# A change to a kernel

A Trainium2 kernel in raw Bass. Each change is traced through the code before it is run; then its result is given, and at the end why.

## The inputs

From the reference program:

~~~python
D_MODEL = 1024
BATCH = 1
SEQ = 512
DEPTH = 2
DEC_BATCH = 8
DEC_SEQ = 4
PAST_LEN = 2048
PAGE_SIZE = 128
N_MIXERS = 2
N_ATTN_LAYERS = (DEPTH + 1) // 2
N_CONV_LAYERS = DEPTH // 2
HEAD_DIM = 64
N_HEADS = D_MODEL // HEAD_DIM
N_KV_HEADS = 4
GQA_GROUP = N_HEADS // N_KV_HEADS
WINDOW = 128
BLOCK = WINDOW
WIN_BUF = min(WINDOW, PAST_LEN)
CONV_WIDTH = 31
D_CONV = D_MODEL
N_GROUPS = 4
EXPERTS_PER_GROUP = 8
N_EXPERTS = N_GROUPS * EXPERTS_PER_GROUP
TOP_K_IN_GROUP = 2
D_EXPERT = D_MODEL // 4
EPS = 1e-6
NEG_INF = -1e30
kernel_name = 'hybrid_swa_sink_conformer_hmoe_step'
_drawn_inputs = setup_inputs
def setup_inputs(seed: int = 0) -> dict:
    key = jax.random.key(seed)
    ks = jax.random.split(key, 32)
    f32 = jnp.float32
    def nrm(k, shape, scale):
        return jax.random.normal(k, shape, f32) * scale
    qkv_out = (N_HEADS + 2 * N_KV_HEADS) * HEAD_DIM
    return {
        'x_prompt': nrm(ks[0], (BATCH, SEQ, D_MODEL), 1.0),
        'x_sample': nrm(ks[1], (DEC_BATCH, DEC_SEQ, D_MODEL), 1.0),
        'cache_k': nrm(ks[2], (N_ATTN_LAYERS, DEC_BATCH, WIN_BUF, N_KV_HEADS, HEAD_DIM), 1.0),
        'cache_v': nrm(ks[3], (N_ATTN_LAYERS, DEC_BATCH, WIN_BUF, N_KV_HEADS, HEAD_DIM), 1.0),
        'state_conv': nrm(ks[4], (N_CONV_LAYERS, DEC_BATCH, CONV_WIDTH - 1, D_CONV), 1.0),
        'w_qkv': nrm(ks[5], (N_ATTN_LAYERS, D_MODEL, qkv_out), D_MODEL ** -0.5),
        'w_o': nrm(ks[6], (N_ATTN_LAYERS, N_HEADS * HEAD_DIM, D_MODEL), (N_HEADS * HEAD_DIM) ** -0.5),
        'attn_sinks': nrm(ks[7], (N_ATTN_LAYERS, N_HEADS), 0.5),
        'w_pw1': nrm(ks[8], (N_CONV_LAYERS, D_MODEL, 2 * D_CONV), D_MODEL ** -0.5),
        'b_pw1': nrm(ks[9], (N_CONV_LAYERS, 2 * D_CONV), 0.02),
        'w_dw': nrm(ks[10], (N_CONV_LAYERS, CONV_WIDTH, D_CONV), CONV_WIDTH ** -0.5),
        'b_dw': nrm(ks[11], (N_CONV_LAYERS, D_CONV), 0.02),
        'conv_ln_g': 1.0 + nrm(ks[12], (N_CONV_LAYERS, D_CONV), 0.02),
        'conv_ln_b': nrm(ks[13], (N_CONV_LAYERS, D_CONV), 0.02),
        'w_pw2': nrm(ks[14], (N_CONV_LAYERS, D_CONV, D_MODEL), D_CONV ** -0.5),
        'b_pw2': nrm(ks[15], (N_CONV_LAYERS, D_MODEL), 0.02),
        'norm_mix_g': 1.0 + nrm(ks[16], (DEPTH, D_MODEL), 0.02),
        'norm_ffn_g': 1.0 + nrm(ks[17], (DEPTH, D_MODEL), 0.02),
        'w_group_router': nrm(ks[18], (DEPTH, D_MODEL, N_GROUPS), D_MODEL ** -0.5),
        'b_group_router': nrm(ks[19], (DEPTH, N_GROUPS), 0.01),
        'w_expert_router': nrm(ks[20], (DEPTH, D_MODEL, N_EXPERTS), D_MODEL ** -0.5),
        'b_expert_router': nrm(ks[21], (DEPTH, N_EXPERTS), 0.01),
        'w_gate': nrm(ks[22], (DEPTH, N_EXPERTS, D_MODEL, D_EXPERT), D_MODEL ** -0.5),
        'w_up': nrm(ks[23], (DEPTH, N_EXPERTS, D_MODEL, D_EXPERT), D_MODEL ** -0.5),
        'w_down': nrm(ks[24], (DEPTH, N_EXPERTS, D_EXPERT, D_MODEL), D_EXPERT ** -0.5),
        'final_norm_g': 1.0 + nrm(ks[25], (D_MODEL,), 0.02),
    }
def setup_inputs(seed=0):
    import zlib
    import numpy as np
    out = dict(_drawn_inputs(seed))
    spreads = {}
    factors = {}
    for name, (base, spread) in spreads.items():
        noise = np.random.default_rng([zlib.crc32(name.encode()), seed]).standard_normal(out[name].shape)
        drawn = base * np.exp(spread * noise) if base else spread * noise
        out[name] = jnp.asarray(drawn.astype(out[name].dtype))
    for name, factor in factors.items():
        out[name] = (out[name] * factor).astype(out[name].dtype)
    return out
~~~

## The kernel

This version passes the check below. Parts that the changes do not touch are left out, as marked.

~~~python
from contextlib import ExitStack
import numpy as np
import concourse.bass as bass
from concourse import mybir
from concourse.alu_op_type import AluOpType as ALU
F32 = mybir.dt.float32
I32 = mybir.dt.int32
U32 = mybir.dt.uint32
ACT = mybir.ActivationFunctionType
AX_X = mybir.AxisListType.X
ds = bass.ds
P = 128
D = 1024
KT = D // P
NP, NB, NQ = 512, 8, 4
NS = NB * NQ
T = NP + NS
TH = T // 2
NT = 5
H, HKV, DH = 16, 4, 64
G4 = H // HKV
# ... lines 22 to 25 left out
UW = HIST + NP + NB * SEG
# ... lines 27 to 31 left out
PAIRS = 2 * T
# ... lines 33 to 36 left out
RING = 3
V_MIX, V_FFN, V_BA, V_BG, V_BDW, V_LNG, V_LNB, V_BPW2, V_DW = 0, 2, 4, 5, 6, 7, 8, 9, 10
NV = V_DW + CW
PE_TAPS = 3
ACT_TAPS = 8
def rows_of(t):
    return P if t < 4 else NS
class Steps:
    def __init__(self, eng, sem, start=0):
        self.eng, self.sem, self.start, self.n = eng, sem, start, 0
# ... lines 47 to 61 left out
def hybrid_step(nc, x_prompt, x_sample, cache_k, cache_v, state_conv, w_qkv, w_o, attn_sinks,
# ... lines 63 to 70 left out
    def sem(name):
        in_use.append(nc.alloc_semaphore(name))
        return in_use[-1]
# ... lines 74 to 77 left out
    with ctx:
        ps = ctx.enter_context(nc.psum_tensor("ps", [P, 8, 512], F32))
        x_T = sb("x_T", [P, KT, T])
        h_T = sb("h_T", [P, KT, T])
        ring = sb("ring", [P, RING, 6144])
        wring = sb("wring", [P, 2, KT, P])
        areaA = sb("areaA", [P, KT * T])
        areaB = sb("areaB", [P, KT * UW])
        areaC = sb("areaC", [P, KT * T])
        areaS = sb("areaS", [P, 5120])
        ident = sb("ident", [P, P])
        ones = sb("ones", [P, P])
        before = sb("before", [P, P])
# ... lines 91 to 96 left out
        pair_rows = nc.dram_tensor("pair_rows", [PAIRS, D], F32, kind="Internal").ap()
        h_flat = h_T[:, :, :].rearrange("p k t -> p (k t)")
        q_T = areaA[:, :].rearrange("p (k t) -> p k t", t=T)
        c_T = q_T
# ... lines 101 to 105 left out
        sink8, sink_row = areaB[:, 4096:4112], small[0:1, 16:32]
        scratch = ring[:, :, :].rearrange("p s n -> p (s n)")
        s_key_rows = scratch[:, 0:2048].rearrange("p (b n) -> p b n", b=NB)
# ... lines 109 to 113 left out
        s_pick, s_sink_col, s_row = scratch[0:H, 7680:7808], small[0:H, 32:33], small[:, 34:36]
        s_sink8 = small[:, 36:37]
        half = lambda a: a.rearrange("p (c t) -> p c t", c=2)
        x_prompt2 = x_prompt.rearrange("b t d -> (b t) d")
        x_sample2 = x_sample.rearrange("b t d -> (b t) d")
# ... lines 119 to 124 stand in the diff
        def load_gateup(sp, l, e, s):
            sp.dma_start(ring_gate(s), w_gate[l, e].rearrange("(k p) f -> p k f", p=P)).then_inc(gateup_landed[l][s], 16)
# ... lines 127 to 132 stand in the diff
            landed = [sem(f"x_landed{t}") for t in range(NT)]
            vals_landed = sem("vals_landed")
            const_step = sem("const_step")
            turned = sem("x_turned")
            copied = sem("x_copied")
            with nc.Block() as block:
                @block.sync
                def _(sp):
# ... lines 141 to 146 stand in the diff
                    rows = [(V_MIX, norm_mix_g), (V_FFN, norm_ffn_g), (V_BA, b_pw1.rearrange("l (a n) -> (l a) n", a=2)),
                            (V_BDW, b_dw), (V_LNG, conv_ln_g), (V_LNB, conv_ln_b), (V_BPW2, b_pw2), (V_DW, w_dw[0])]
                    for at, src in rows:
                        act.dma_start(vals[at:at + src.shape[0], :], src).then_inc(vals_landed, 16)
# ... lines 151 to 180 left out
                def _(v):
                    v.wait_ge(turned, 1)
                    v.tensor_copy(chan[:, :, :].rearrange("p k n -> p (k n)"), ps[:, 7, 0:KT * NV]).then_inc(copied, 1)
                    for t in range(NT):
                        r, b = rows_of(t), 2 * (t % 3)
                        v.wait_ge(turned, t + 2)
                        v.tensor_copy(x_T[:, :, t * P:t * P + r],
                                      ps[:, b:b + 2, :].rearrange("p b (k t) -> p (b k) t", t=P)[:, :, 0:r]).then_inc(copied, 1)
        def norm_stage(name, gain):
            sq = areaS[:, 0:2 * T].rearrange("p (b t) -> p b t", b=2)
            rstd = areaS[:, 2 * T:3 * T]
            squared, used = sem(name + "_squared"), sem(name + "_used")
            rooted, step = sem(name + "_rooted"), sem(name + "_step")
            out = sem(name + "_out")
            with nc.Block() as block:
                @block.scalar
                def _(act):
                    for k in range(KT):
                        if k >= 2:
                            act.wait_ge(used, k - 1)
                        nc.scalar.activation(sq[:, k % 2, :], x_T[:, k, :], ACT.Square).then_inc(squared, 1)
                    act.wait_ge(used, KT)
                    nc.scalar.activation(half(rstd), ps[:, 0:2, 0:TH], ACT.Sqrt, scale=1.0 / D,
                                         bias=eps_col).then_inc(rooted, 1)
                @block.tensor
                def _(pe):
                    for k in range(KT):
                        pe.wait_ge(squared, k + 1)
                        for c in range(2):
                            mm = pe.matmul(ps[:, c, 0:TH], ones[:, :], sq[:, k % 2, c * TH:(c + 1) * TH],
                                           start=(k == 0), stop=(k == KT - 1))
                        mm.then_inc(used, 1)
                @block.vector
                def _(v):
                    s = Steps(v, step)
                    v.wait_ge(rooted, 1)
                    s.link(v.reciprocal(rstd, rstd))
                    for k in range(KT):
                        v.scalar_tensor_tensor(h_T[:, k, :], x_T[:, k, :], chan[:, k, gain:gain + 1], rstd,
                                               ALU.mult, ALU.mult).then_inc(out, 1)
                    v.wait_ge(out, KT)
        def matmul_block(pe, s, operand):
            for k in range(KT):
                for c in range(2):
# ... lines 225 to 237 stand in the diff
            tables, masks = sem("alibi_step"), sem("sample_mask_step")
            keys_turned, keys_kept = sem("keys_turned"), sem("keys_kept")
            dist = areaC[:, 0:256]
            s_dist = areaC[:, 256:256 + NK]
# ... lines 242 to 249 left out
            pick_dram = nc.inline_tensor(pick, "head_pick").ap()
            row_dram = nc.inline_tensor(row_vals, "row_values").ap()
            with nc.Block() as block:
                @block.gpsimd
                def _(gp):
# ... lines 255 to 274 left out
                    d.link(gp.tensor_copy(s_bias[:, :, WIN:NK], s_dist[:, WIN:NK].unsqueeze(1).to_broadcast([P, NB, NS])))
# ... lines 276 to 280 left out
                    d.link(gp.tensor_scalar(s_bias, s_bias, s_row[:, 1:2], None, ALU.mult))
# ... lines 282 to 304 stand in the diff
                    pe.wait_ge(v_landed, 16)
                    for t in range(NT):
                        r, b = rows_of(t), 4 + t % 4
                        if t >= 4:
                            pe.wait_ge(v_kept, t - 3)
                        for k in range(KT):
                            mm = pe.matmul(ps[0:r, b, 0:256], h_T[:, k, t * P:t * P + r], w_v[:, k, :],
# ... lines 312 to 318 stand in the diff
                    for b in range(NB):
                        for m in range(2):
                            n = 2 * b + m
                            mm = pe.transpose(ps[:, 4 + n // 4, (n % 4) * P:(n % 4 + 1) * P],
                                              s_key_rows[:, b, m * P:(m + 1) * P], ident[:, :])
# ... lines 324 to 330 stand in the diff
                def _(act):
                    act.wait_ge(keys_turned, 1)
                    nc.scalar.activation(s_keys_T.rearrange("p b m s -> p (b m s)"),
                                         ps[:, 4:8, :].rearrange("p c n -> p (c n)"), ACT.Copy).then_inc(keys_kept, 1)
                    with act.Fori(0, 4) as n:
                        act.wait_ge(projected[0], n + 1)
                        nc.scalar.activation(half(q_T[:, ds(2 * n, 1), :].rearrange("p k t -> p (k t)")),
                                             ps[:, 0:2, 0:TH], ACT.Copy).then_inc(kept[0], 1)
                    act.wait_ge(projected[0], 5)
                    nc.scalar.activation(half(k_T[:, 0, :]), ps[:, 0:2, 0:TH], ACT.Copy).then_inc(kept[0], 1)
                    act.wait_ge(keys_kept, 1)
                @block.vector
                def _(v):
                    for t in range(NT):
                        r, b = rows_of(t), 4 + t % 4
                        v.wait_ge(v_projected, t + 1)
                        v.tensor_copy(v_rows[0:r, t, :], ps[0:r, b, 0:256]).then_inc(v_kept, 1)
                    with v.Fori(0, 4) as n:
                        v.wait_ge(projected[1], n + 1)
                        v.tensor_copy(half(q_T[:, ds(2 * n + 1, 1), :].rearrange("p k t -> p (k t)")),
                                      ps[:, 2:4, 0:TH]).then_inc(kept[1], 1)
                    v.wait_ge(projected[1], 5)
                    v.tensor_copy(half(k_T[:, 1, :]), ps[:, 2:4, 0:TH]).then_inc(kept[1], 1)
        def prompt_attention_stage():
# ... lines 355 to 363 left out
            mixed, sunk, normed = sem("mixed"), sem("sunk"), sem("normed")
# ... lines 365 to 370 left out
            turned = ps[:, 4:6, :].rearrange("p c (h s) -> p (c h) s", s=P)
# ... lines 372 to 558 left out
        def sample_attention_stage():
# ... lines 560 to 568 left out
            turned, kept, mixed = sem("sample_turned"), sem("sample_kept"), sem("sample_mixed")
# ... lines 570 to 573 left out
            with nc.Block() as block:
                @block.sync
                def _(sp):
                    for new, old in ((k_sample, cache_k), (v_sample, cache_v)):
                        sp.dma_start(new[0, :, 0:WIN - NQ].rearrange("b s g d -> b s (g d)"),
                                     old[0, :, NQ:WIN].rearrange("b s g d -> b s (g d)")).then_inc(kv_stored, 16)
                    sp.dma_start(v_prompt[0, 0].rearrange("s g d -> s (g d)"), v_rows[:, 3, :]).then_inc(kv_stored, 16)
# ... lines 581 to 586 stand in the diff
                        sp.dma_start(k_sample[0, b, WIN - NQ:WIN].rearrange("s g d -> s (g d)"),
                                     ks_out[NQ * b:NQ * b + NQ, :]).then_inc(kv_stored, 16)
                @block.tensor
                def _(pe):
                    for g in range(HKV):
                        lo, m = DH * (g % 2), g // 2
# ... lines 593 to 623 left out
                def _(act):
                    act.wait_ge(shifted, 2)
                    nc.scalar.activation(probs, probs, ACT.Exp, scale=0.125).then_inc(exped, 1)
                    nc.scalar.activation(gap, gap, ACT.Exp, scale=0.125).then_inc(exped, 1)
                    act.wait_ge(turned, 1)
                    nc.scalar.activation(p_T.rearrange("p b r -> p (b r)"), ps[:, 0:2, :].rearrange("p c n -> p (c n)"),
                                         ACT.Copy).then_inc(kept, 1)
                @block.vector
                def _(v):
# ... lines 633 to 653 left out
                    for a in range(2):
                        v.tensor_copy(o_twice[:, :, a, :], ps[:, 4, :].rearrange("p (b d) -> p b d", d=DH)).then_inc(o_ready, 1)
                    v.wait_ge(o_turned, 1)
                    spread = ps[:, 6:8, :].rearrange("p c (b r) -> p (c b) r", r=P)
                    for g in range(HKV):
                        for a in range(2):
                            first = 32 * g + 16 * (g // 2) + NQ * a
                            for i in range(2):
                                src = spread[DH * a:DH * a + DH, :, first + 8 * i:first + 8 * i + NQ]
                                dst = o_T[DH * a:DH * a + DH, 2 * g + i, NP:T].rearrange("p (b t) -> p b t", t=NQ)
                                v.tensor_copy(dst, src).then_inc(o_kept, 1)
                    v.wait_ge(o_kept, 16)
        def project_back_stage(name, w, operand, offset, l, rows_stored, stores):
# ... lines 667 to 673 stand in the diff
            route_landed[l] = sem(f"route_weights_landed{l}")
# ... lines 675 to 682 stand in the diff
                    sp.dma_start(b_col[NG:NR], b_expert_router[l:l + 1, :].rearrange("l g -> g l")).then_inc(route_landed[l], 16)
                    with sp.Fori(1, 4) as n:
                        for s in range(2):
                            sp.wait_ge(projected[s], n)
                            sp.dma_start(wring[:, s], columns(w, (2 * n + s) * P)).then_inc(landed[s], 16)
# ... lines 688 to 692 left out
                def _(pe):
                    def sums(k, s, first, last):
                        pe.wait_ge(squared, k + 1)
# ... lines 696 to 714 left out
                def _(v):
                    with v.Fori(0, 4) as n:
                        for s in range(2):
                            v.wait_ge(projected[s], n + 1)
                            xs = half(x_T[:, ds(2 * n + s, 1), :].rearrange("p k t -> p (k t)"))
                            off = 0.0 if offset is None else \
                                chan[:, ds(2 * n + s, 1), offset:offset + 1].rearrange("p k n -> p (k n)")
                            v.scalar_tensor_tensor(xs, ps[:, 2 * s:2 * s + 2, 0:TH], off, xs,
                                                   ALU.add, ALU.add).then_inc(added[s], 1)
                @block.scalar
                def _(act):
                    def square(n, first):
                        for s in range(2):
                            act.wait_ge(added[s], n + 1)
                            if not first:
                                act.wait_ge(summed, 2 * n + s - 1)
                            nc.scalar.activation(sq[:, s, :], x_T[:, ds(2 * n + s, 1), :].rearrange("p k t -> p (k t)"),
                                                 ACT.Square).then_inc(squared, 1)
# ... lines 733 to 735 left out
        def conv_stage():
            u_T = areaB[:, :].rearrange("p (k n) -> p k n", k=KT)
            u_seg = u_T[:, :, HIST + NP:UW].rearrange("p k (b n) -> p k b n", b=NB)
            state_rows = areaS[0:4 * HIST, 0:2048].rearrange("p (i n) -> p i n", i=2)
            sig = areaS[:, 2048:2048 + T]
            prod = areaS[:, 2592:2592 + NS * CW].rearrange("p (r w) -> p r w", w=CW)
# ... lines 742 to 748 stand in the diff
            product_ready, product_added = sem("product_ready"), sem("product_added")
            hist_copied, u_part = sem("hist_copied"), sem("u_part")
            tap_step, seg_step = sem("tap_step"), sem("seg_step")
            stored = sem("conv_stored")
            products = areaC[:, 0:2048].rearrange("p (b n) -> p b n", b=4)
            product_sum = areaC[:, 2048:2560]
# ... lines 755 to 758 left out
            col = lambda k, n: chan[:, ds(k, 1), n:n + 1].rearrange("p k n -> p (k n)")
            shifted = lambda k, j: u_T[:, ds(k, 1), j:j + NP].rearrange("p k n -> p (k n)")
            with nc.Block() as block:
# ... lines 762 to 769 stand in the diff
                        sp.dma_start(wring[:, 0], columns(w, k * P)).then_inc(landed[0], 16)
                        sp.wait_ge(gate_done, k)
                        sp.dma_start(wring[:, 1], columns(w, k * P + D)).then_inc(landed[1], 16)
                    sp.wait_ge(stored, 16)
                @block.tensor
                def _(pe):
# ... lines 776 to 812 left out
                    value(7)
# ... lines 814 to 819 stand in the diff
                        for j in range(PE_TAPS):
                            d = nc.scalar.activation(diag[:, b, j, :], ident[:, :], ACT.Copy,
                                                     scale=chan[:, ds(k, 1), V_DW + j:V_DW + j + 1].rearrange("p k n -> p (k n)"))
                        d.then_inc(diag_ready, 1)
                    def sigmoid(k):
                        act.wait_ge(gate_done, k + 1)
                        after(act, u_done, 2 * k)
                        nc.scalar.activation(half(sig), ps[:, 2:4, 0:TH], ACT.Sigmoid,
                                             bias=chan[:, ds(k, 1), V_BG:V_BG + 1].rearrange("p k n -> p (k n)")).then_inc(sig_done, 1)
                    def multiply(k, first):
                        act.wait_ge(u_done, 2 * k + 2)
                        for m in range(ACT_TAPS):
# ... lines 832 to 835 left out
                            nc.scalar.activation(products[:, m % 4, :], shifted(k, PE_TAPS + m), ACT.Copy,
                                                 scale=col(k, V_DW + PE_TAPS + m)).then_inc(product_ready, 1)
# ... lines 838 to 901 left out
                def _(gp):
# ... lines 903 to 917 left out
                    def add(k):
                        after(gp, conv_done, k)
                        for m in range(1, ACT_TAPS):
# ... lines 921 to 923 left out
                            gp.tensor_tensor(product_sum, products[:, 0, :] if m == 1 else product_sum,
                                             products[:, m % 4, :], ALU.add).then_inc(product_added, 1)
# ... lines 926 to 930 left out
        def layernorm_stage():
            u_T = areaB[:, :].rearrange("p (k n) -> p k n", k=KT)
            u_seg = u_T[:, :, HIST + NP:UW].rearrange("p k (b n) -> p k b n", b=NB)
            u_turned, u_kept = sem("u_turned"), sem("u_rows_kept")
            tail = areaS[0:HIST, 0:1024]
            fresh = areaS[0:NS, 1024:2048]
            fresh_T = areaS[:, 3680:3680 + KT * NS].rearrange("p (k t) -> p k t", k=KT)
# ... lines 938 to 953 stand in the diff
                        mm = pe.transpose(ps[0:NS, 6 + k // 4, (k % 4) * P:(k % 4 + 1) * P],
                                          fresh_T[:, k, :], ident[:, :])
                    mm.then_inc(u_turned, 1)
                    for k in range(KT):
                        pe.wait_ge(squared, k + 1)
                        for c in range(2):
                            mm = pe.matmul(ps[:, 2 + c, 0:TH], ones[:, :], sq[:, k % 2, c * TH:(c + 1) * TH],
                                           start=(k == 0), stop=(k == KT - 1))
                        mm.then_inc(summed, 1)
# ... lines 963 to 969 stand in the diff
                    v.wait_ge(u_turned, 1)
                    v.tensor_copy(tail, ps[0:HIST, 4:6, :].rearrange("p c n -> p (c n)")).then_inc(u_kept, 1)
                    v.tensor_copy(fresh, ps[0:NS, 6:8, :].rearrange("p c n -> p (c n)")).then_inc(u_kept, 1)
                    v.wait_ge(rooted, 1)
                    v.reciprocal(rstd, rstd).then_inc(inverted, 1)
                    v.wait_ge(inverted, 1)
                    for k in range(KT):
# ... lines 977 to 982 stand in the diff
                        sp.dma_start(conv_sample[0, b, HIST - NQ:HIST, :], fresh[NQ * b:NQ * b + NQ, :]).then_inc(u_stored, 16)
                @block.scalar
                def _(act):
                    for k in range(KT):
                        act.wait_ge(centred, k + 1)
                        if k >= 2:
                            act.wait_ge(summed, k - 1)
                        nc.scalar.activation(sq[:, k % 2, :], c_T[:, k, :], ACT.Square).then_inc(squared, 1)
                    act.wait_ge(summed, KT)
                    nc.scalar.activation(half(rstd), ps[:, 2:4, 0:TH], ACT.Sqrt, scale=1.0 / D, bias=eps_col).then_inc(rooted, 1)
                    for k in range(KT):
                        act.wait_ge(scaled, k + 1)
# ... lines 995 to 1008 left out
        pair_no, rank, weight = part(2 * NT), part(2 * NT), part(2 * NT)
# ... lines 1010 to 1035 left out
        def route_stage(l):
            std, rstd = areaB[:, 0:T], areaB[:, T:2 * T]
            h_out = areaB[:, 2048:2048 + 3 * D].rearrange("p (b n) -> p b n", b=3)
            logits_T = areaB[0:NR, 5120:5120 + T]
            rooted, scaled, logits_T_done, logits_T_kept = sem(f"rooted{l}"), sem(f"h_scaled{l}"), sem(f"logits_T_done{l}"), sem(f"logits_T_kept{l}")
            logits_done, turned, kept = sem(f"logits_done{l}"), sem(f"h_turned{l}"), sem(f"h_kept{l}")
# ... lines 1042 to 1050 left out
                def _(sp):
                    for t in range(NT):
                        r = rows_of(t)
                        sp.wait_ge(kept, t + 1)
                        sp.dma_start(h_rows[t * P:t * P + r, :], h_out[0:r, t % 3, :]).then_inc(h_stored[t % 3], 16)
                    for b in range(3):
                        sp.wait_ge(h_stored[b], 16 * (2 if b < 2 else 1))
                @block.gpsimd
                def _(gp):
                    gp.iota(pair_no, [[T, 2], [P, NT]], base=1, channel_multiplier=1,
                            allow_small_or_imprecise_dtypes=True).then_inc(filled, 1)
                    gp.iota(g_rev, [[-1, NE]], base=NE, channel_multiplier=0,
                            allow_small_or_imprecise_dtypes=True).then_inc(filled, 1)
                    gp.memset(logits, 0.0).then_inc(filled, 1)
                    gp.memset(rows_in, 0.0).then_inc(filled, 1)
                    gp.wait_ge(filled, 4)
# ... lines 1067 to 1355 left out
        def overflow_stage(l, turn_rows, gate_and_up, turn_hidden, down, keep_turned, silu_gate, keep_hidden_T,
# ... lines 1357 to 1360 left out
            with nc.Block() as block:
# ... lines 1362 to 1372 left out
                def _(sp):
                    def body(e, n, j):
                        sp.wait_ge(o["idle"], n + 1)
                        for dst, src in ((ring_gate(0), w_gate), (ring_up(0), w_up)):
                            sp.dma_start(dst, src[l, ds(e, 1)].rearrange("e (k p) f -> p (e k) f", p=P)).then_inc(o["landed"], 16)
                        sp.dma_start(ring_down(0), w_down[l, ds(e, 1)].rearrange("e (k p) n -> p (e k) n", p=P)).then_inc(o["landed"], 16)
                    over(sp, body)
# ... lines 1380 to 1422 left out
                def _(v):
# ... lines 1424 to 1429 left out
                    def body(e, n, j):
                        v.wait_ge(o["silued"], n + 1)
                        v.tensor_tensor(hid, gated, ps[0:CAP, 2, F:2 * F], ALU.mult).then_inc(o["hid_ready"], 1)
                        v.wait_ge(o["down_done"], n + 1)
                        v.tensor_copy(rows_out[0:CAP, 0, 512:D], ps[0:CAP, 5, :]).then_inc(o["out_kept"], 1)
# ... lines 1435 to 1532 stand in the diff
        load_stage()
# ... lines 1534 to 1537 left out
        project_back_stage("w_o", w_o[0], o_T, None, 0, kv_stored, 4 + 2 * NB)
# ... lines 1539 to 1570 left out
~~~

## The check

Each version is built for the chip and then run in the instruction-level simulator with its race detector on. The run must end, and the outputs must be finite and agree with the reference within bounds. A version can fail by a data race, a semaphore race, a deadlock, NaN or inf, wrong values, a read of memory that it has not written, or a refusal by the build. The simulator fills memory that was never written with NaN and refuses most reads of bytes that still belong to an earlier tile. The race detector takes semaphore waits and drains, with what follows from them, as order. Queue order serves between TensorE's matmuls and transposes, except in the row-tile case below; on another engine it does not order a compute instruction's write after an earlier compute instruction's read, whatever the distance. It also counts as data races, when nothing orders them, two engines on one PSUM bank and 32-partition quadrant, reads included; two matmuls from different row tiles of one tiling mode into one bank and quadrant; and two Pool instructions in which different Q7 cores both read or both write the same 16 partitions, the cores being counted from each operand's start partition. A wait on an engine's compute instruction covers its earlier compute instructions. Most reads of SBUF or PSUM bytes last written under another tensor's name are refused, padding included.

## Change 1, to the kernel above

~~~diff
--- before.py
+++ after.py
@@ -119,6 +119,13 @@
         ring_gate = lambda s: ring[:, s, 0:2048].rearrange("p (k f) -> p k f", f=F)
         ring_up = lambda s: ring[:, s, 2048:4096].rearrange("p (k f) -> p k f", f=F)
         ring_down = lambda s: ring[:, s, 4096:6144].rearrange("p (k n) -> p k n", n=D)
+        columns_landed = {}
+        def columns(w, at):
+            return w.rearrange("(k p) n -> p k n", p=P)[:, :, ds(at, P)]
+        def first_columns(sp, name, w, at):
+            columns_landed[name] = [nc.alloc_semaphore(f"{name}_weights_landed{s}") for s in range(2)]
+            for s in range(2):
+                sp.dma_start(wring[:, s], columns(w, at[s])).then_inc(columns_landed[name][s], 16)
         gateup_landed, down_landed = {}, {}
         route_landed = {}
         b_col = small[0:NR, 80:81]
@@ -127,6 +134,12 @@
             sp.dma_start(ring_up(s), w_up[l, e].rearrange("(k p) f -> p k f", p=P)).then_inc(gateup_landed[l][s], 16)
         def load_down(sp, l, e, s):
             sp.dma_start(ring_down(s), w_down[l, e].rearrange("(k p) n -> p k n", p=P)).then_inc(down_landed[l][s], 16)
+        w_v = areaB[:, 4352:6400].rearrange("p (k n) -> p k n", k=KT)
+        qk_landed, v_landed = [sem(f"qk_weights_landed{s}") for s in range(2)], sem("v_weights_landed")
+        w_q = w_qkv[0][:, 0:1024].rearrange("(k p) (m a i c) -> m a i p k c", p=P, m=2, a=2, i=G4)
+        def load_queries(sp, j):
+            for a in range(2):
+                sp.dma_start(wring[:, j % 2, :, a * DH:(a + 1) * DH], w_q[j // 4, a, j % 4]).then_inc(qk_landed[j % 2], 16)
         def load_stage():
             x_in = areaS[:, :].rearrange("p (t d) -> p t d", t=NT)
             vals = areaA[0:NV, 0:D]
@@ -141,6 +154,9 @@
                     for t in range(NT):
                         src = x_prompt2[t * P:(t + 1) * P, :] if t < 4 else x_sample2
                         sp.dma_start(x_in[0:rows_of(t), t, :], src).then_inc(landed[t], 16)
+                    sp.dma_start(w_v, w_qkv[0][:, 1280:1536].rearrange("(k p) n -> p k n", p=P)).then_inc(v_landed, 16)
+                    load_queries(sp, 0)
+                    load_queries(sp, 1)
                 @block.scalar
                 def _(act):
                     one = lambda a: a.rearrange("(a n) -> a n", a=1)
@@ -225,13 +241,7 @@
                     mm = pe.matmul(ps[:, 2 * s + c, 0:TH], wring[:, s, k, :], operand[:, k, c * TH:(c + 1) * TH],
                                    start=(k == 0), stop=(k == KT - 1))
             return mm
-        def columns(w, at):
-            return w.rearrange("(k p) n -> p k n", p=P)[:, :, ds(at, P)]
         def qkv_stage():
-            w_v = areaS[:, 0:2048].rearrange("p (k n) -> p k n", k=KT)
-            w = w_qkv[0]
-            landed = [sem(f"qk_weights_landed{s}") for s in range(2)]
-            v_landed = sem("v_weights_landed")
             projected = [sem(f"qk_projected{s}") for s in range(2)]
             kept = [sem(f"qk_kept{s}") for s in range(2)]
             v_projected, v_kept = sem("v_projected"), sem("v_kept")
@@ -282,23 +292,17 @@
                     c.wait()
                 @block.sync
                 def _(sp):
-                    sp.dma_start(w_v, w[:, 1280:1536].rearrange("(k p) n -> p k n", p=P)).then_inc(v_landed, 16)
-                    wq = w[:, 0:1024].rearrange("(k p) (m a i c) -> m a i p k c", p=P, m=2, a=2, i=G4)
-                    for j in range(8):
-                        m, i, s = j // 4, j % 4, j % 2
-                        if j >= 2:
-                            sp.wait_ge(projected[s], j // 2)
-                        for a in range(2):
-                            sp.dma_start(wring[:, s, :, a * DH:(a + 1) * DH], wq[m, a, i]).then_inc(landed[s], 16)
-                        if j == 1:
-                            sp.dma_start(sink_row, attn_sinks).then_inc(sink_landed, 16)
-                            sp.dma_start(s_pick, pick_dram).then_inc(sink_landed, 16)
-                            sp.dma_start(s_sink_col, attn_sinks.rearrange("l h -> h l")).then_inc(sink_landed, 16)
-                            sp.dma_start(s_row, row_dram).then_inc(sink_landed, 16)
-                            sp.dma_start(s_key_rows, cache_k[0].rearrange("b s g d -> s b (g d)")).then_inc(cache_landed, 16)
+                    sp.dma_start(sink_row, attn_sinks).then_inc(sink_landed, 16)
+                    sp.dma_start(s_pick, pick_dram).then_inc(sink_landed, 16)
+                    sp.dma_start(s_sink_col, attn_sinks.rearrange("l h -> h l")).then_inc(sink_landed, 16)
+                    sp.dma_start(s_row, row_dram).then_inc(sink_landed, 16)
+                    sp.dma_start(s_key_rows, cache_k[0].rearrange("b s g d -> s b (g d)")).then_inc(cache_landed, 16)
+                    for j in range(2, 8):
+                        sp.wait_ge(projected[j % 2], j // 2)
+                        load_queries(sp, j)
                     for m in range(2):
                         sp.wait_ge(projected[m], 4)
-                        sp.dma_start(wring[:, m], columns(w, 1024 + m * P)).then_inc(landed[m], 32)
+                        sp.dma_start(wring[:, m], columns(w_qkv[0], 1024 + m * P)).then_inc(qk_landed[m], 32)
                     sp.dma_start(s_val_rows, cache_v[0].rearrange("b s g d -> s b (g d)")).then_inc(vcache_landed, 16)
                 @block.tensor
                 def _(pe):
@@ -312,7 +316,7 @@
                                            start=(k == 0), stop=(k == KT - 1))
                         mm.then_inc(v_projected, 1)
                     for s in range(2):
-                        pe.wait_ge(landed[s], 32)
+                        pe.wait_ge(qk_landed[s], 32)
                         matmul_block(pe, s, h_T).then_inc(projected[s], 1)
                     pe.wait_ge(cache_landed, 16)
                     pe.wait_ge(v_kept, NT)
@@ -324,7 +328,7 @@
                     mm.then_inc(keys_turned, 1)
                     with pe.Fori(1, 5) as n:
                         for s in range(2):
-                            pe.wait_ge(landed[s], 32 * n + 32)
+                            pe.wait_ge(qk_landed[s], 32 * n + 32)
                             pe.wait_ge(kept[s], n)
                             matmul_block(pe, s, h_T).then_inc(projected[s], 1)
                 @block.scalar
@@ -581,6 +585,7 @@
                     for b in range(NB):
                         sp.dma_start(v_sample[0, b, WIN - NQ:WIN].rearrange("s g d -> s (g d)"),
                                      v_rows[NQ * b:NQ * b + NQ, 4, :]).then_inc(kv_stored, 16)
+                    first_columns(sp, "w_o", w_o[0], (0, P))
                     sp.wait_ge(k_kept, 2)
                     sp.dma_start(k_prompt[0, 0].rearrange("s g d -> s (g d)"), k_out).then_inc(kv_stored, 16)
                     for b in range(NB):
@@ -667,7 +672,7 @@
             sq = areaB[:, 0:2 * T].rearrange("p (b t) -> p b t", b=2)
             gateup_landed[l] = [sem(f"gateup_landed{l}{s}") for s in range(RING)]
             down_landed[l] = [sem(f"down_landed{l}{s}") for s in range(RING)]
-            landed = [sem(f"{name}_weights_landed{s}") for s in range(2)]
+            landed = columns_landed[name]
             projected = [sem(f"{name}_projected{s}") for s in range(2)]
             added = [sem(f"{name}_added{s}") for s in range(2)]
             squared, summed = sem(f"{name}_squared"), sem(f"{name}_summed")
@@ -675,8 +680,6 @@
             with nc.Block() as block:
                 @block.sync
                 def _(sp):
-                    for s in range(2):
-                        sp.dma_start(wring[:, s], columns(w, s * P)).then_inc(landed[s], 16)
                     sp.dma_start(w_route[:, :, 0:NG], w_group_router[l].rearrange("(k p) g -> p k g", p=P)).then_inc(route_landed[l], 16)
                     sp.dma_start(w_route[:, :, NG:NR], w_expert_router[l].rearrange("(k p) g -> p k g", p=P)).then_inc(route_landed[l], 16)
                     sp.dma_start(b_col[0:NG], b_group_router[l:l + 1, :].rearrange("l g -> g l")).then_inc(route_landed[l], 16)
@@ -742,7 +745,7 @@
             diag = areaS[:, 3584:3584 + 2 * PE_TAPS * P].rearrange("p (b w c) -> p b w c", b=2, w=PE_TAPS)
             w = w_pw1[0]
             state_landed, state_turned, hist_ready = sem("state_landed"), sem("state_turned"), sem("hist_ready")
-            landed = [sem(f"pw1_landed{s}") for s in range(2)]
+            landed = columns_landed["pw1"]
             val_done, gate_done = sem("pw1_value_done"), sem("pw1_gate_done")
             sig_done, u_done, diag_ready = sem("sigmoid_done"), sem("u_done"), sem("diag_ready")
             taps_done, conv_done = sem("pe_taps_done"), sem("conv_done")
@@ -762,8 +765,6 @@
                 @block.sync
                 def _(sp):
                     sp.dma_start(state_rows, state_conv[0].rearrange("(i b) r n -> (b r) i n", i=2)).then_inc(state_landed, 16)
-                    for s in range(2):
-                        sp.dma_start(wring[:, s], columns(w, s * D)).then_inc(landed[s], 16)
                     sp.dma_start(conv_sample[0, :, 0:HIST - NQ], state_conv[0, :, NQ:HIST]).then_inc(stored, 16)
                     with sp.Fori(1, KT) as k:
                         sp.wait_ge(val_done, k)
@@ -814,6 +815,13 @@
                     gate(7)
                     taps(6, 0, False)
                     taps(7, 1, False)
+                    pe.wait_ge(u_done, 2 * KT)
+                    for k in range(KT):
+                        pe.wait_ge(conv_done, k + 1)
+                        pe.wait_ge(seg_step, 7 * (k + 1))
+                        for c in range(2):
+                            pe.matmul(ps[:, c, 0:TH], ones[:, :], c_T[:, k, c * TH:(c + 1) * TH],
+                                      start=(k == 0), stop=(k == KT - 1))
                 @block.scalar
                 def _(act):
                     def diags(k, b):
@@ -938,16 +946,11 @@
             fresh_ready = sem("u_fresh_ready")
             sq = areaS[:, 2048:2048 + 2 * T].rearrange("p (b t) -> p b t", b=2)
             rstd = areaS[:, 2048 + 2 * T:2048 + 3 * T]
-            meaned, centred, squared, summed = sem("ln_meaned"), sem("ln_centred"), sem("ln_squared"), sem("ln_summed")
+            centred, squared, summed = sem("ln_centred"), sem("ln_squared"), sem("ln_summed")
             rooted, inverted, scaled, out = sem("ln_rooted"), sem("ln_inverted"), sem("ln_scaled"), sem("ln_out")
             with nc.Block() as block:
                 @block.tensor
                 def _(pe):
-                    for k in range(KT):
-                        for c in range(2):
-                            mm = pe.matmul(ps[:, c, 0:TH], ones[:, :], c_T[:, k, c * TH:(c + 1) * TH],
-                                           start=(k == 0), stop=(k == KT - 1))
-                    mm.then_inc(meaned, 1)
                     pe.wait_ge(fresh_ready, 1)
                     for k in range(KT):
                         pe.transpose(ps[0:HIST, 4 + k // 4, (k % 4) * P:(k % 4 + 1) * P], u_T[:, k, NP:NP + HIST], ident[:, :])
@@ -963,7 +966,6 @@
                 @block.vector
                 def _(v):
                     v.tensor_copy(fresh_T.rearrange("p k (b t) -> p k b t", b=NB), u_seg[:, :, :, HIST:SEG]).then_inc(fresh_ready, 1)
-                    v.wait_ge(meaned, 1)
                     for k in range(KT):
                         v.scalar_tensor_tensor(half(c_T[:, k, :]), ps[:, 0:2, 0:TH], -1.0 / D, half(c_T[:, k, :]),
                                                ALU.mult, ALU.add).then_inc(centred, 1)
@@ -977,6 +979,7 @@
                         v.tensor_tensor(c_T[:, k, :], c_T[:, k, :], rstd, ALU.mult).then_inc(scaled, 1)
                 @block.sync
                 def _(sp):
+                    first_columns(sp, "w_pw2", w_pw2[0], (0, P))
                     sp.wait_ge(u_kept, 2)
                     sp.dma_start(conv_prompt[0, 0], tail).then_inc(u_stored, 16)
                     for b in range(NB):
@@ -1435,98 +1438,136 @@
                     over(v, body, table)
         def combine_stage(l):
             final = l == 1
-            pairs = areaB[:, 0:4 * D].rearrange("p (b c n) -> p b c n", b=2, c=2)
-            mixed_rows = areaA[:, 0:2 * D].rearrange("p (b n) -> p b n", b=2)
-            x_rows = areaA[:, 2 * D:4 * D].rearrange("p (b n) -> p b n", b=2)
+            flat = ring[:, :, :].rearrange("p s n -> p (s n)")
+            pairs = flat[:, 0:NT * 2 * D].rearrange("p (t c n) -> p t c n", t=NT, c=2)
+            x_rows = flat[:, NT * 2 * D:NT * 3 * D].rearrange("p (t n) -> p t n", t=NT)
+            diag = areaB[:, 0:2 * NT * P].rearrange("p (t c n) -> p t c n", t=NT, c=2)
             gain = areaC[:, 0:D]
             square = areaC[:, D:2 * D]
-            y_rows = areaC[:, 2 * D:4 * D].rearrange("p (b n) -> p b n", b=2)
             ssq, rstd = small[:, 120:125], small[:, 125:130]
-            landed = [sem(f"pairs_landed{l}{b}") for b in range(2)]
-            first_scaled, mixed, turned, added = sem(f"first_scaled{l}"), sem(f"pairs_mixed{l}"), sem(f"mixed_turned{l}"), sem(f"mixed_added{l}")
-            gain_landed, x_kept, summed = sem(f"gain_landed{l}"), sem(f"x_rows_kept{l}"), sem(f"final_summed{l}")
-            rooted, inverted, y_ready = sem(f"final_rooted{l}"), sem(f"final_inverted{l}"), sem(f"y_ready{l}")
-            squared = sem(f"final_squared{l}")
-            y_stored = [sem(f"y_stored{l}{b}") for b in range(2)]
-            with nc.Block() as block:
-                @block.sync
-                def _(sp):
-                    if final:
-                        sp.dma_start(gain, final_norm_g.rearrange("(a n) -> a n", a=1).to_broadcast([P, D])).then_inc(gain_landed, 16)
-                    by_choice = pair_rows.rearrange("(c t) n -> t c n", c=2)
-                    for t in range(NT):
-                        r = rows_of(t)
-                        if t >= 2:
-                            sp.wait_ge(mixed, t - 1)
-                        sp.dma_start(pairs[0:r, t % 2], by_choice[t * P:t * P + r]).then_inc(landed[t % 2], 16)
-                    if final:
+            landed = [sem(f"pairs_landed{l}{t}") for t in range(NT)]
+            banks = lambda t: ps[:, 2 * (t % 4):2 * (t % 4) + 2, :]
+            def load_pairs(sp):
+                by_choice = pair_rows.rearrange("(c t) n -> t c n", c=2)
+                for t in range(NT):
+                    r = rows_of(t)
+                    sp.dma_start(pairs[0:r, t], by_choice[t * P:t * P + r]).then_inc(landed[t], 16)
+            def to_stream():
+                diag_ready, summed, added = sem("weights_diag_ready"), sem("pairs_summed"), sem("pairs_added")
+                with nc.Block() as block:
+                    @block.sync
+                    def _(sp):
+                        load_pairs(sp)
+                        first_columns(sp, "pw1", w_pw1[0], (0, D))
+                    @block.tensor
+                    def _(pe):
+                        for t in range(NT):
+                            r = rows_of(t)
+                            pe.wait_ge(landed[t], 16)
+                            pe.wait_ge(diag_ready, 2 * t + 2)
+                            if t >= 4:
+                                pe.wait_ge(added, t - 3)
+                            for k in range(KT):
+                                out = banks(t)[:, k // 4, (k % 4) * P:(k % 4) * P + r]
+                                for c in range(2):
+                                    mm = pe.matmul(out, pairs[0:r, t, c, k * P:(k + 1) * P], diag[0:r, t, c, 0:r],
+                                                   start=(c == 0), stop=(c == 1))
+                            mm.then_inc(summed, 1)
+                    @block.vector
+                    def _(v):
+                        for t in range(NT):
+                            for c in range(2):
+                                v.tensor_scalar(diag[:, t, c, :], ident[:, :], weight[:, c * NT + t:c * NT + t + 1], None,
+                                                ALU.mult).then_inc(diag_ready, 1)
+                        for t in range(NT):
+                            r = rows_of(t)
+                            v.wait_ge(summed, t + 1)
+                            xs = x_T[:, :, t * P:t * P + r]
+                            v.tensor_tensor(xs, banks(t).rearrange("p c (k t) -> p (c k) t", t=P)[:, :, 0:r],
+                                            xs, ALU.add).then_inc(added, 1)
+                        v.wait_ge(added, NT)
+            def to_outputs():
+                turned, summed = sem("x_rows_turned"), sem("final_summed")
+                first_added, squared, rooted, inverted = sem("first_added"), sem("final_squared"), sem("final_rooted"), sem("final_inverted")
+                scaled, gain_landed, y_stored = sem("y_scaled"), sem("gain_landed"), sem("y_stored")
+                y_ready = [sem(f"y_ready{t}") for t in range(NT)]
+                on_pool = (1, 3)
+                with nc.Block() as block:
+                    @block.sync
+                    def _(sp):
+                        load_pairs(sp)
                         for t in range(NT):
                             r = rows_of(t)
                             dst = y_prompt.rearrange("b t d -> (b t) d")[t * P:(t + 1) * P, :] if t < 4 \
                                 else y_sample.rearrange("b t d -> (b t) d")
-                            sp.wait_ge(y_ready, t + 1)
-                            sp.dma_start(dst, y_rows[0:r, t % 2, :]).then_inc(y_stored[t % 2], 16)
-                        sp.wait_ge(y_stored[0], 48)
-                        sp.wait_ge(y_stored[1], 32)
-                @block.scalar
-                def _(act):
-                    for t in range(NT):
-                        r, b = rows_of(t), t % 2
-                        act.wait_ge(landed[b], 16 * (t // 2) + 16)
-                        if t >= 2:
-                            act.wait_ge(summed if final else turned, t - 1)
-                        nc.scalar.activation(mixed_rows[0:r, b, :], pairs[0:r, b, 0, :], ACT.Copy,
-                                             scale=weight[0:r, t:t + 1]).then_inc(first_scaled, 1)
-                        if final:
+                            sp.wait_ge(y_ready[t], 1)
+                            sp.dma_start(dst, pairs[0:r, t, 1, :]).then_inc(y_stored, 16)
+                        sp.wait_ge(y_stored, 16 * NT)
+                    @block.tensor
+                    def _(pe):
+                        for t in range(NT):
+                            r = rows_of(t)
+                            if t >= 4:
+                                pe.wait_ge(first_added, t - 3)
+                            for k in range(KT):
+                                mm = pe.transpose(banks(t)[0:r, k // 4, (k % 4) * P:(k % 4 + 1) * P],
+                                                  x_T[:, k, t * P:t * P + r], ident[:, :])
+                            mm.then_inc(turned, 1)
+                    @block.gpsimd
+                    def _(gp):
+                        gp.dma_start(gain, final_norm_g.rearrange("(a n) -> a n", a=1).to_broadcast([P, D])).then_inc(gain_landed, 16)
+                        gp.wait_ge(gain_landed, 16)
+                        for n, t in enumerate(on_pool):
+                            r = rows_of(t)
+                            gp.wait_ge(scaled, n + 1)
+                            gp.tensor_tensor(pairs[0:r, t, 1, :], pairs[0:r, t, 0, :], gain[0:r, :], ALU.mult).then_inc(y_ready[t], 1)
+                    @block.scalar
+                    def _(act):
+                        def root(t):
+                            r = rows_of(t)
                             act.wait_ge(summed, t + 1)
-                            nc.scalar.activation(square[0:r, :], x_rows[0:r, b, :], ACT.Square,
+                            nc.scalar.activation(square[0:r, :], x_rows[0:r, t, :], ACT.Square,
                                                  accum_out=ssq[0:r, t:t + 1]).then_inc(squared, 1)
                             act.wait_ge(squared, t + 1)
                             nc.scalar.activation(rstd[0:r, t:t + 1], ssq[0:r, t:t + 1], ACT.Sqrt, scale=1.0 / D,
                                                  bias=eps_col[0:r]).then_inc(rooted, 1)
-                @block.vector
-                def _(v):
-                    if final:
-                        v.wait_ge(gain_landed, 16)
-                    for t in range(NT):
-                        r, b = rows_of(t), t % 2
-                        v.wait_ge(first_scaled, t + 1)
-                        v.scalar_tensor_tensor(mixed_rows[0:r, b, :], pairs[0:r, b, 1, :], weight[0:r, NT + t:NT + t + 1],
-                                               mixed_rows[0:r, b, :], ALU.mult, ALU.add).then_inc(mixed, 1)
-                        v.wait_ge(turned, t + 1)
-                        if not final:
-                            xs = x_T[:, :, t * P:t * P + r]
-                            v.tensor_tensor(xs, ps[:, 2 * b:2 * b + 2, :].rearrange("p c (k t) -> p (c k) t", t=P)[:, :, 0:r],
-                                            xs, ALU.add).then_inc(added, 1)
-                            continue
-                        v.wait_ge(mixed, t + 1)
-                        if t >= 2:
-                            v.wait_ge(y_ready, t - 1)
-                        v.tensor_tensor(x_rows[0:r, b, :], ps[0:r, 2 * b:2 * b + 2, :].rearrange("p c n -> p (c n)"),
-                                        mixed_rows[0:r, b, :], ALU.add).then_inc(summed, 1)
-                        v.wait_ge(rooted, t + 1)
-                        v.reciprocal(rstd[0:r, t:t + 1], rstd[0:r, t:t + 1]).then_inc(inverted, 1)
-                        v.wait_ge(inverted, t + 1)
-                        if t >= 2:
-                            v.wait_ge(y_stored[b], 16 * (t // 2))
-                        v.scalar_tensor_tensor(y_rows[0:r, b, :], x_rows[0:r, b, :], rstd[0:r, t:t + 1], gain[0:r, :],
-                                               ALU.mult, ALU.mult).then_inc(y_ready, 1)
-                @block.tensor
-                def _(pe):
-                    for t in range(NT):
-                        r, b = rows_of(t), t % 2
-                        if t >= 2:
-                            pe.wait_ge(summed if final else added, t - 1)
-                        if not final:
-                            pe.wait_ge(mixed, t + 1)
-                        for k in range(KT):
-                            at = (k % 4) * P
-                            if final:
-                                mm = pe.transpose(ps[0:r, 2 * b + k // 4, at:at + P], x_T[:, k, t * P:t * P + r], ident[:, :])
-                            else:
-                                mm = pe.transpose(ps[:, 2 * b + k // 4, at:at + r], mixed_rows[0:r, b, k * P:(k + 1) * P],
-                                                  ident[0:r, 0:r])
-                        mm.then_inc(turned, 1)
+                        for t in range(NT):
+                            root(t)
+                            if t in on_pool:
+                                act.wait_ge(inverted, t + 1)
+                                r = rows_of(t)
+                                nc.scalar.activation(pairs[0:r, t, 0, :], x_rows[0:r, t, :], ACT.Copy,
+                                                     scale=rstd[0:r, t:t + 1]).then_inc(scaled, 1)
+                    @block.vector
+                    def _(v):
+                        def add_up(t):
+                            r = rows_of(t)
+                            v.wait_ge(turned, t + 1)
+                            v.wait_ge(landed[t], 16)
+                            v.scalar_tensor_tensor(x_rows[0:r, t, :], pairs[0:r, t, 0, :], weight[0:r, t:t + 1],
+                                                   banks(t)[0:r].rearrange("p c n -> p (c n)"), ALU.mult, ALU.add).then_inc(first_added, 1)
+                            v.wait_ge(first_added, t + 1)
+                            v.scalar_tensor_tensor(x_rows[0:r, t, :], pairs[0:r, t, 1, :], weight[0:r, NT + t:NT + t + 1],
+                                                   x_rows[0:r, t, :], ALU.mult, ALU.add).then_inc(summed, 1)
+                        def finish(t):
+                            r = rows_of(t)
+                            v.wait_ge(rooted, t + 1)
+                            v.reciprocal(rstd[0:r, t:t + 1], rstd[0:r, t:t + 1]).then_inc(inverted, 1)
+                            if t in on_pool:
+                                return
+                            v.wait_ge(inverted, t + 1)
+                            v.wait_ge(gain_landed, 16)
+                            v.scalar_tensor_tensor(pairs[0:r, t, 1, :], x_rows[0:r, t, :], rstd[0:r, t:t + 1], gain[0:r, :],
+                                                   ALU.mult, ALU.mult).then_inc(y_ready[t], 1)
+                        add_up(0)
+                        for t in range(1, NT):
+                            add_up(t)
+                            finish(t - 1)
+                        finish(NT - 1)
+            if final:
+                to_outputs()
+            else:
+                to_stream()
         kv_stored = sem("kv_stored")
         sink_landed, s_q_ready = sem("sink_landed"), sem("sample_q_ready")
         cache_landed, vcache_landed = sem("cache_landed"), sem("vcache_landed")
~~~

### Trace

1. The hunks, in order.
- H1 moves `columns` up and adds `columns_landed` and `first_columns`: two raw semaphores, two DMAs into `wring`.
- H2 puts `w_v` in `areaB[:, 4352:6400]` and adds `qk_landed`, `v_landed`, `w_q` and `load_queries`.
- H3 issues the `w_v` load and queries 0 and 1 in `load_stage`.
- H4 to H7 adapt `qkv_stage`: sink and cache loads go first, then j = 2..7, with semaphores renamed.
- H8 prefetches `w_o` in sample attention. H9 and H10 take its semaphores in `project_back_stage`.
- H11 and H12 do the same for `pw1` in conv.
- H13 adds mean matmuls into banks 0-1 at the end of conv's PE program.
- H14 and H15 drop `meaned` and its matmuls from layernorm. H16 prefetches `w_pw2`.
- H17 rewrites combine: `pairs` and `x_rows` in `ring`, `diag` in `areaB`, and layer-specific `to_stream` and `to_outputs`.

2. Bounds of `w_v`. Do columns up to 6400 fit? The state has 30 rows per batch and a segment adds 4, so UW = 30 + 512 + 8·34 = 814 and `areaB` has 6512 columns. They fit. `x_in` fills all 5120 columns of `areaS`, so the old place could not have taken a load-stage DMA. `sink8` ends at 4112. The other `areaB` tenants of the attention stages stand in lines that are left out, so overlap with them cannot be settled here. `norm_stage` uses only `areaS`, `x_T` and `h_T`.

3. Counts of `qk_landed`. `load_queries(sp, 0)` gives [0] 32 and j = 1 gives [1] 32, and the first wait is 32. In the Fori, n = 1 waits 64 (j = 2, 3), n = 3 waits 128 (j = 6, 7), and n = 4 waits 160, met by the columns DMA adding 32. Can a later DMA fill an earlier count? Before j = 2 sync waits `projected[0] >= 1`, which PE reaches only after consuming 32. Before j = 6 it waits 3, after PE consumed 96. The same wait protects `wring` from overwrite. `w_q[j // 4, a, j % 4]` matches the old `wq[m, a, i]`. Closed by `sp.wait_ge(projected[j % 2], j // 2)`.

4. Sink and cache loads. They were issued after j = 1 and waited on nothing then either; now they precede j = 2. Their targets are `small`, and `ring` columns 0:2048 and 7680:7808, apart from `wring` and `w_v`. `sink_landed` still receives four increments of 16.

5. Semaphore life. Are the prefetch semaphores released before use? `in_use` suggests periodic release, in omitted lines. `qk_landed` is made beside `gateup_landed`, as early as anything; `kv_stored`, also made by `sem` before `load_stage()`, is still used in `project_back_stage("w_o", ...)`, so no release can fall before qkv. `first_columns` uses `nc.alloc_semaphore`, so its semaphores stay out of `in_use`, and pw1's can cross a boundary after combine.

6. `wring` at the prefetches. For `w_o` the last printed readers are the qkv matmuls, in an earlier block. For `pw1` the last are the `w_o` matmuls. For `w_pw2` the last are `value(7)` and `gate(7)`, and layernorm is the next block. In each case two DMAs go to two semaphores, 16 each, as the removed lines did, with columns (0, P), (0, D) and (0, P) unchanged. The refill loops from n = 1 are unchanged. The name passed with `w_pw2` is in an omitted line.

7. Conv means. Are banks 0-1 free? Values are projected there, and `sigmoid` shows two `u_done` per k (`after(act, u_done, 2 * k)`), so `pe.wait_ge(u_done, 2 * KT)` = 16 follows the last use of both halves. Is c_T complete? For k = 0 PE waits `conv_done` 1 and `seg_step` 7; for k = 7, 8 and 56. The incrementing lines are among those left out, so seven per k cannot be confirmed. Can it deadlock? `taps(7, 1, False)` is issued before these waits, so nothing `conv_done` needs from PE comes after them. Start at k = 0 and stop at k = 7 cover one group per bank, c = 0 in bank 0 and c = 1 in bank 1, so no group clears the other's bits.

8. Reading the means without `meaned`. Vector reads `ps[:, 0:2, 0:TH]` in the following block, with no semaphore on the matmuls. Is the block boundary enough? In `load_stage` the last x_T copy ends the printed vector body with no later wait, and `norm_stage`'s ACT reads `x_T` first with none either; the passing kernel rests on the boundary there, unless an omitted line waits. The same boundary separates PE's c_T reads from the in-place centring. PE's remaining layernorm writes are banks 2-3 and 4-7, not 0-1.

9. `to_stream`, sizes. `ring` has 18432 columns; pairs take 10240 and x_rows reach 15360. `diag` takes 1280 columns of `areaB`, inside what old `pairs` used. `weight` survived a larger use of `areaB`. For t = 4 `diag` is built from all 128 partitions of `weight`, while only 32 rows are tokens. Could those be unwritten? `gp.memset(logits, 0.0)` prepares the padding rows for whole-tile routing, though the computation of `weight` is omitted. The matmul uses only `diag[0:r, t, c, 0:r]`.

10. `to_stream`, arithmetic. The stationary operand is [r, 128 channels] and the moving one is diagonal [r, r], so the output is [128, r], pair row times weight, summed over c. Start at c = 0 clears bits for the whole bank; per the Trainium skill's PSUM page data stays, and earlier k groups in it have finished. c = 1 then adds on bits just set. t = 0..3 use bank pairs 0-1, 2-3, 4-5, 6-7; t = 4 returns to 0-1 after `added >= 1`. `diag_ready` waits are 2, 4, .. 10. The K = 32 tile starts at partition 0 for both matmuls, so only one row tile is involved. The vector add has one PSUM input. Closed.

11. `to_outputs`, order. PE at t = 4 waits `first_added >= 1`, and only that vector instruction reads the bank. Vector runs add_up(0), add_up(1), finish(0), .. add_up(4), finish(3), finish(4). ACT at t = 1 waits `inverted >= 2`, from finish(1), which needs add_up(2) and `rooted >= 2`; ACT issued that root already. At t = 3 finish(3) needs add_up(4), whose `turned >= 5` needs only `first_added >= 1`. No cycle.

12. In-place reuse of pairs. Vector's y write to `pairs[t, 1]` follows its own earlier read; queue order would not serve. It waits `rooted >= t + 1`, ACT rooted after `summed >= t + 1`, and that increment is on the read itself. ACT's overwrite of `pairs[t, 0]` also follows `summed`, which covers the earlier first-added instruction. Pool waits `scaled` 1 for t = 1 and 2 for t = 3, after those same events. `square` is rewritten only after the wait on `squared`. The reciprocal's reader waits `inverted`, on ACT and on Vector.

13. Pool legality. All its operands are SBUF, both instructions start at partition 0 with 128 rows, so each core keeps its own partitions, and `gain` is waited on by both users. The broadcast DMA from Pool has no cast. The `y_ready[t]` semaphores are separate since two engines produce them. `y_stored` is waited only at 80, the full total of five DMAs, which no partial set of completions can meet.

14. Weighing. No printed line gives a fault. The riskiest new access is the vector read of banks 0-1 in layernorm after `meaned` was dropped, closed by the boundary between the two blocks as in step 8. Next is the in-place pairs reuse, closed by `act.wait_ge(summed, t + 1)`. Left open are the unseen `areaB` layout and the seven `seg_step` counts per k. The forecast is a pass.

Verdict before the run: it passes the check (chance of passing: 80 in 100).

### Result

The version passed the check.

## Why change 1 passed

A near version failed with a semaphore race:

~~~text
SemaphoreRace: Pool (I-3526) clears semaphore 240:pw1_weights_landed0 from 16 to 0 but is not ordered after these increments of it, which may then land after it:
  SP (I-3393) (incremented it to 16)
~~~

From that version to this one:

~~~diff
--- before.py
+++ after.py
@@ -124,5 +124,5 @@
             return w.rearrange("(k p) n -> p k n", p=P)[:, :, ds(at, P)]
         def first_columns(sp, name, w, at):
-            columns_landed[name] = [sem(f"{name}_weights_landed{s}") for s in range(2)]
+            columns_landed[name] = [nc.alloc_semaphore(f"{name}_weights_landed{s}") for s in range(2)]
             for s in range(2):
                 sp.dma_start(wring[:, s], columns(w, at[s])).then_inc(columns_landed[name][s], 16)
~~~

The weak point is the life of a prefetch's semaphore. `to_stream` issues `first_columns(sp, "pw1", w_pw1[0], (0, D))`, and nothing in that block waits for those DMAs. Conv consumes them through `landed = columns_landed["pw1"]`. What keeps this right is `columns_landed[name] = [nc.alloc_semaphore(...)]`, because `sem` does `in_use.append(nc.alloc_semaphore(name))`, and a raw semaphore never enters that list.

The near version differs only there: it called `sem(f"{name}_weights_landed{s}")`. Its run shows Pool (I-3526) clearing `pw1_weights_landed0` from 16 to 0 with no order after the increment by SP (I-3393). The message gives the rule that decides the case: a clear must be ordered after every earlier increment of that semaphore. The clearing code is left out. That it walks `in_use` between combine and conv is likely, since the one-line edit removes the report. Even an ordered clear would take away the 16 that conv's wait needs (not run).

Some of the other new accesses close in printed code. `y_stored` is waited on only at its total of 80. Each in-place write to `pairs` follows `summed` or `rooted`, and PE reuses banks 0-1 at t = 4 only after `added` or `first_added` reaches 1.

On a chip. No chip run of this version is shown, and a pass in the simulator leaves that open.

The trace in hindsight. The forecast was right. Step 5 decided it: the prefetch semaphores "stay out of `in_use`, and pw1's can cross a boundary after combine", which is what the near version broke. The closing step ranked the read of banks 0-1 first instead.
Step 2 is false in "`norm_stage` uses only `areaS`, `x_T` and `h_T`": it also reads `ones`, `chan` and `eps_col`, and uses PSUM banks 0-1.
Steps 2, 5, 6, 7, 8 and 9 rest partly on left-out lines: the `areaB` layout, the release code, the stage order, seven `seg_step` per k, what a block boundary orders, and how `weight` is filled. For the checker, the pass settles the doubts on `w_v`, on `seg_step` and on dropping `meaned`.

To carry over. When a DMA is moved into an earlier stage than its wait, check how its semaphore is allocated and whether any bulk clear of registered semaphores falls between the increment and the wait.
